# A change to a kernel

A Trainium2 kernel in Tile. Each change is traced through the code before it is run; then its result is given, and at the end why.

## The inputs

From the reference program:

~~~python
D_MODEL = 1024
BATCH = 1
SEQ = 512
DEPTH = 2
N_A_LAYERS = DEPTH // 2
N_B_LAYERS = DEPTH - N_A_LAYERS
N_DENSE_FFN = (DEPTH + 1) // 2
N_MOE_FFN = DEPTH // 2
S5_GROUP = 16
S5_GROUPS = D_MODEL // S5_GROUP
S5_STATE = 64
S5_DT_MIN = 1e-3
S5_DT_MAX = 1e-1
MLA_HEADS = 8
QK_NOPE = 128
QK_ROPE = 64
V_DIM = 128
Q_LORA = 256
KV_LORA = 128
ROPE_THETA = 10000.0
Q_BLOCK = 128
FFN_DIM = 2816
N_EXPERTS = 8
TOP_K = 2
EXPERT_DIM = 3584
ROUTE_BLOCK = 128
ALPHA = (2.0 * DEPTH) ** 0.25
BETA = (8.0 * DEPTH) ** -0.25
LN_EPS = 1e-5
RMS_EPS = 1e-6
kernel_name = 'yoco_s5_mla_moe_deepnorm'
~~~

The reference program's inputs, by name, type and shape:

~~~text
x: float32 [1, 512, 1024]
s5_lam_re: float32 [1, 64, 64]
s5_lam_im: float32 [1, 64, 64]
s5_log_step: float32 [1, 64]
s5_b_re: float32 [1, 64, 64, 16]
s5_b_im: float32 [1, 64, 64, 16]
s5_c_re: float32 [1, 64, 16, 64]
s5_c_im: float32 [1, 64, 16, 64]
s5_d: float32 [1, 1024]
s5_w_glu: float32 [1, 1024, 2048]
mla_q_w_a: float32 [1, 1024, 256]
mla_q_norm: float32 [1, 256]
mla_q_w_b: float32 [1, 256, 1536]
mla_o_w: float32 [1, 1024, 1024]
kv_w_a: float32 [1024, 192]
kv_norm: float32 [128]
kv_w_b: float32 [128, 2048]
ffn_w_in: float32 [1, 1024, 5632]
ffn_w_out: float32 [1, 2816, 1024]
moe_router: float32 [1, 1024, 8]
moe_w_in: float32 [1, 8, 1024, 7168]
moe_w_out: float32 [1, 8, 3584, 1024]
ln_g: float32 [2, 2, 1024]
ln_b: float32 [2, 2, 1024]
~~~

## The kernel

This version passes the check below. Parts that the changes do not touch are left out, as marked.

~~~python
import math
from contextlib import ExitStack
import concourse.bass as bass
import concourse.tile as tile
from concourse import mybir
F = mybir.dt.float32
R = mybir.dt.float32r
H = mybir.dt.float16
I32 = mybir.dt.int32
AF = mybir.ActivationFunctionType
OP = mybir.AluOpType
AX = mybir.AxisListType
D = 1024
KD = 8
SEQ = 512
TT = 4
G, NP, GC = 64, 64, 16
L = 8
NJ = SEQ // L
FFN = 2816
NF = FFN // 128
HEADS = 8
NE = 8
ED = 3584
# ... lines 25 to 30 stand in the diff
LAST = RANKS[-1]
TAIL = 10
WAIT = 4
LNE = 400
STEPS = [s.split() for s in "S0,m0 S1,Q0 m1,Q1,S2,m2 r0,e0 Q2,S3,m3 e1,Q3,,r2 n2 n3".split(",")]
MOE = [rc for ph in PLAN for rc in sorted(((r, c) for c in range(NCH) for r in ph),
       key=lambda rc: ((rc[1] + 0.5) * (1 - TAIL / NCH if ph == PLAN[-1] and rc[0] != LAST else 1), -rc[1]))]
# ... lines 38 to 46 left out
MLA_ORDER = "O0 R0 s0 s0 O1 R1 s1 s0 s1 O2 R2 s2 s1 s2 T0 O3 R3 s3 s2 s3 p0 T1 s3 g0 a0 T2 a1 A0 T3 a2 A1 r0 a3 q0 A2 r1 v0 q1 v1 t0 A3 r2 v2 t1 q2 r3 k0 v3 t2 q3 t3"
GLU_ORDER = "M0 c2 E0 s0 M1 M2 E1 s1 s0 s1 s0 s1 T0 E2 s2 s2 T1 M3 E3 s2 s3 s3 s3 a0 T2 T3 a1 b0 c4 c3 b1"
# ... lines 49 to 57 left out
class Stream:
# ... lines 59 to 62 left out
    def load(self, upto, alloc=None):
        while self.loaded < min(upto, len(self.chunks)):
            i = self.loaded
            dst = alloc() if alloc else self.k.big.tile([128, 2048], F, name="raw", tag="r8", bufs=6)
# ... lines 67 to 71 left out
    def convert(self, upto, alloc=None, scale=None):
        nc = self.k.nc
        while self.split < min(upto, len(self.chunks)):
# ... lines 75 to 96 left out
    def get(self, i, ahead=True):
        self.convert(i + (2 if ahead else 1))
        self.load(i + (4 if ahead else 3))
        return self.out.pop(i)
class Kernel:
# ... lines 102 to 106 left out
    def pool(self, name, side, **kw):
        p = self.tc.alloc_tile_pool(name=name, bufs=1, side=side, **kw)
        self.pools.append(p)
        return p
    def close(self):
        for p in reversed(self.pools):
            if not p._released:
                p.release()
# ... lines 115 to 117 left out
    def consts(self):
        nc = self.nc
        p = self.cp = self.pool("consts", "left")
        jp = p.tile([128, 128], I32, name="jp")
        nc.gpsimd.iota(jp, pattern=[[1, 128]], base=0, channel_multiplier=-1)
        self.ident = p.tile([128, 128], F, name="ident")
        nc.vector.tensor_scalar(self.ident, jp, 0.0, None, op0=OP.is_equal)
        self.identr = p.tile([128, 128], R, name="identr")
        nc.vector.tensor_scalar(self.identr, jp, 0.0, None, op0=OP.is_equal)
        self.identh = p.tile([128, 128], H, name="identh")
        nc.vector.tensor_scalar(self.identh, jp, 0.0, None, op0=OP.is_equal)
        self.maskr = p.tile([128, 128], R, name="maskr")
        nc.vector.tensor_scalar(self.maskr, jp, 0.0, NEG, op0=OP.is_gt, op1=OP.mult)
        self.before = p.tile([128, 128], H, name="before")
        nc.vector.tensor_scalar(self.before, jp, 0.0, None, op0=OP.is_gt)
        self.ones = p.tile([128, 128], H, name="ones")
        nc.vector.memset(self.ones, 1.0)
        self.sm = self.pool("small", "left")
    def small(self, shape, name, dtype=F, bufs=4):
        return self.sm.tile(shape, dtype, name=name, tag=name, bufs=bufs)
    def rsqrt(self, vs, mul, add):
        V = self.nc.vector
# ... lines 140 to 143 left out
        for v, h, y, t in w:
            V.tensor_scalar(y.bitcast(I32), h.bitcast(I32), -0.5, RSQRT, op0=OP.mult, op1=OP.add)
        for _ in range(3):
# ... lines 147 to 164 left out
    def ln(self, x, sums, t=None, by=1.0):
        V = self.nc.vector
        m = self.ln_sq(x, sums)
        if t is not None:
# ... lines 169 to 171 left out
        if t is None:
# ... lines 173 to 176 left out
        if t is None:
# ... lines 178 to 181 left out
    def ln_sq(self, x, sums):
        nc = self.nc
        V = nc.vector
# ... lines 185 to 187 left out
        else:
            V.tensor_reduce(nm, sums, axis=AX.X, op=OP.add)
# ... lines 190 to 193 left out
    def ln_norm(self, ms, by=1.0):
        nc = self.nc
        rs = self.rsqrt([ss for _, _, ss in ms], 1.0 / D, 1e-5 * by * by)
        nbs = [self.small([128, 1], "ln_nb") for _ in ms]
        for (x, nm, ss), r, nb in zip(ms, rs, nbs):
            nc.vector.tensor_mul(nb, nm, r)
        for (x, nm, ss), r, nb in zip(ms, rs, nbs):
            nc.scalar.activation(x, x, AF.Identity, scale=r, bias=nb)
# ... lines 202 to 220 left out
    def warm(self, n):
        p = self.bank("warm").rearrange("p (a b) -> p a b", a=4)
        for _ in range(n):
            self.nc.tensor.matmul(p, self.identr, self.identr[:, None].to_broadcast([128, 4, 128]), start=True, stop=True)
    def mm3(self, out, lh, ll, rh, rl, first, last, **kw):
        mm = self.nc.tensor.matmul
        mm(out, lh, rh, start=first, stop=False, **kw)
        mm(out, lh, rl, start=False, stop=False, **kw)
        mm(out, ll, rh, start=False, stop=last, **kw)
# ... lines 230 to 234 left out
    def glu_mms(self, acc, tt, kp, w):
        ts = slice(tt * 128, (tt + 1) * 128)
        for j in range(2):
            k = 2 * kp + j
            o = k % 4 * 512
            self.mm3(acc, self.xh[:, k, ts], self.xl[:, k, ts], w[0][:, o:o + 512], w[1][:, o:o + 512], k == 0, k == KD - 1)
    def glu_quarter(self, q, st, before=None):
        acc = [self.bank("glu") for _ in range(TT)]
# ... lines 243 to 251 left out
    def glu_last(self, st):
        ws = [st.out.pop(i) for i in (6, 7)]
        first = {}
        ln, acc = {}, {}
        room = self.slot("room", F)
# ... lines 257 to 287 left out
    def ffn_chunks(self):
        w = self.A["ffn_w_in"][0].rearrange("(k p) (v f) -> p k v f", p=128, v=2)
        c = []
        for f in range(NF):
            c.append([(w[:, :, v, f * 128:(f + 1) * 128], v * 1024, (v + 1) * 1024,
                       lambda d: d.rearrange("p (k f) -> p k f", k=KD)) for v in range(2)])
# ... lines 294 to 300 left out
    def ffn_f(self, f, w, t0, t1):
# ... lines 302 to 305 left out
        for v, p in enumerate((pg, pu)):
            for k in range(KD):
                c = slice(v * 1024 + k * 128, v * 1024 + (k + 1) * 128)
                self.mm3(p, wh[:, c], wl[:, c], self.xh[:, k, t0:t1], self.xl[:, k, t0:t1], k == 0, k == KD - 1)
# ... lines 310 to 312 left out
        if f // 2 not in self.h:
            h = self.slot("ffh", low=f >= 16).rearrange("p (f a t) -> p f a t", a=2, f=4)
# ... lines 315 to 319 left out
    def wf(self):
        w = self.wp.tile([128, 2, 2048], H, name="wf", tag="wf", bufs=2)
        return w[:, 0], w[:, 1]
    def slot(self, name, dtype=H, low=False):
        shape = [128, 4096 if dtype == H else 2048]
        if low:
            return self.sl.tile(shape, dtype, name=name, tag="s8", bufs=2)
        return self.sp.tile(shape, dtype, name=name, tag="s8", bufs=9)
    def pair(self):
        w = self.slot("wp")
        return w[:, :2048], w[:, 2048:]
    def ffn_out(self, st, ahead):
        nchunk = NF // 2
        acc = [[self.bank() for _ in range(2)] for _ in range(TT)]
        for c in range(nchunk - 2):
# ... lines 335 to 338 left out
            ahead(c)
# ... lines 340 to 351 left out
    def residual(self, tt, acc, t=None):
# ... lines 353 to 377 left out
    def mla_setup(self):
        nc = self.nc
        mp = self.mp = self.pool("mla", "left")
# ... lines 381 to 389 left out
    def mla_room(self):
        self.ch, self.cl = (t.rearrange("p (k t) -> p k t", k=4) for t in self.pair())
        self.qa = [t.rearrange("p (k t) -> p k t", k=4) for t in self.pair()]
        self.nt = self.slot("nt", F)
        self.rq = [self.slot("rq", F, low=True) for _ in range(2)]
    def mla_a(self, tt, wa):
# ... lines 396 to 398 left out
        for k in range(KD):
            for c0, c1, n, base in ((0, 192, 192, 0), (192, 448, 256, 768)):
                wh, wl = wa[k // 4]
                o = base + (k % 4) * n
                self.mm3(p[:, c0:c1], self.xh[:, k, ts], self.xl[:, k, ts], wh[:, o:o + n], wl[:, o:o + n],
                         k == 0 and c0 == 0, k == KD - 1, skip_group_check=True)
# ... lines 405 to 424 left out
    def mla_a2(self, tt, n4):
# ... lines 426 to 432 left out
        nc.vector.tensor_sub(self.cl[:, :, ts], pv, self.ch[:, :, ts])
    def mla_rope_q(self, tt, w):
# ... lines 435 to 438 left out
        for k in range(2):
            self.mm3(p, self.ch[:, k, ts], self.cl[:, k, ts], wh[:, k * 512:(k + 1) * 512],
                     wl[:, k * 512:(k + 1) * 512], k == 0, k == 1)
        r = self.rq[tt % 2]
        q4, t2 = (r[:, i * 512:(i + 1) * 512].rearrange("p (h v n) -> p h v n", h=HEADS, v=2) for i in range(2))
# ... lines 444 to 448 left out
        nc.vector.tensor_mul(t2, sw, sin)
        nc.vector.tensor_mul(q4, p4, cos)
        P.tensor_add(q4, q4, t2)
    def mla_rope_s(self, tt):
        nc = self.nc
        r = self.rq[tt % 2]
        qs = r[:, 1024:1536].bitcast(H).rearrange("p (h v n) -> p h v n", h=HEADS, v=2)
# ... lines 456 to 458 left out
    def mla_rope_t(self, tt):
        nc = self.nc
        ts = slice(tt * 128, (tt + 1) * 128)
        for hf in range(2):
            pt = self.ps.tile([128, 512], H, name="ps", tag="ps", bufs=8)
            qs = self.rq[tt % 2][:, 1024:1536].bitcast(H)
# ... lines 465 to 468 left out
    def mla_v(self, tt, w):
        nc = self.nc
        ts = slice(tt * 128, (tt + 1) * 128)
        for hg in range(2):
# ... lines 473 to 475 left out
            self.mm3(p, self.ch[:, 2, ts], self.cl[:, 2, ts], w[0][:, hs], w[1][:, hs], True, True)
            self.parts(vh[:, tt], vl[:, tt], p, 1.0 / WS)
    def mla_qk(self, h, wq, wk):
        nc = self.nc
        out = self.slot("qk")[:, :2048].rearrange("p (a t) -> p a t", a=4)
        p = [self.bank() for _ in range(2)]
        for k in range(2):
            s = slice(k * 1024 + h * 128, k * 1024 + (h + 1) * 128)
            self.mm3(p[0], wq[0][:, s], wq[1][:, s], self.ch[:, k], self.cl[:, k], k == 0, k == 1)
        s = slice(h * 128, h * 128 + 128)
        self.mm3(p[1], wk[0][:, s], wk[1][:, s], self.ch[:, 2], self.cl[:, 2], True, True)
# ... lines 487 to 492 left out
    def mla_scores(self, h, qb, qk):
# ... lines 494 to 502 left out
        mm(p[:, :n], qa, self.cl[:, 3, :n], start=False, stop=True)
        return p
    def mla_soft(self, qb, p):
# ... lines 506 to 508 left out
        nc.vector.tensor_reduce(nm, p[:, :n], axis=AX.X, op=OP.max, negate=True)
# ... lines 510 to 551 left out
    def mla(self, st):
        nc = self.nc
        c0 = self.c_mla
        X = self.X
        ln, acc, n4, w = {}, {}, {}, {}
        self.tp.release()
# ... lines 558 to 571 left out
        room = [self.slot("room", F)]
# ... lines 573 to 592 left out
        def val(tt):
            if not self.v:
                for hg in range(2):
                    t = self.slot("v1") if hg else self.big.tile([128, 4096], H, name="v0", tag="r8", bufs=6)
# ... lines 597 to 613 left out
        pt = self.slot("pt", low=True)
        self.pt = [pt[:, :2048], pt[:, 2048:]]
        del pt
        ep = self.pool("softmax", "left")
# ... lines 618 to 621 left out
        part = {}
        def out_part(tt, c):
            if tt not in part:
                part[tt] = [self.bank() for _ in range(2)]
            self.out_mms(part[tt], (self.xh[:, 2 * c:2 * c + 2], self.xl[:, 2 * c:2 * c + 2]), tt, wo[c], c == 0, c == 3)
        for h in range(HEADS + 1):
            if h == HEADS:
                qk = self.qa = self.ch = self.cl = None
# ... lines 630 to 645 left out
            for qb in range(TT):
                if h < HEADS:
                    p = self.mla_scores(h, qb, qk)
                if h:
                    low = self.mla_pt(qb)
                soft = [m for m in soft if next(m)]
                if h:
                    low()
# ... lines 654 to 670 left out
        ep.release()
        wo.append(st.out.pop(c0 + 9))
        self.route_setup()
        room = self.slot("room", F)[:, :D]
# ... lines 675 to 694 left out
        wo.clear()
        self.route_l(2)
        self.route_t(3)
        self.route_l(3)
        self.route_x(3)
        self.dump("x3", X)
    def route_setup(self):
# ... lines 702 to 708 stand in the diff
        if tt == 0:
            self.nc.sync.dma_start(self.XD[SEQ:], self.X[:, 0])
    def route_t(self, tt):
        nc = self.nc
        x = self.X[:, tt]
        xt = self.x3t[:, tt % 2]
        for hf in range(2):
# ... lines 716 to 724 left out
    def route_l(self, tt):
        nc = self.nc
        if self.lg is None:
# ... lines 728 to 730 left out
        for k in range(KD):
            nc.tensor.matmul(lg[:, tt * NE:(tt + 1) * NE], xt[:, k], self.wr[:, k], start=k == 0, stop=k == KD - 1)
    def route_x(self, tt):
        nc = self.nc
        x = self.X[:, tt]
        nc.scalar.activation(self.xfh[:, tt], x, AF.Copy, scale=XS)
        nc.vector.scalar_tensor_tensor(self.xfl[:, tt], x, XS, self.xfh[:, tt], op0=OP.mult, op1=OP.subtract)
    def route(self, lg):
        nc = self.nc
        p = self.rp
        V = nc.vector
        bc = lambda a, s: a.to_broadcast(s)
# ... lines 743 to 751 stand in the diff
        def t2(name, n=TT):
            return p.tile([128, n], F, name=name)
        ev = self.iof[:, :NE]
        em = p.tile([128, NE], F, name="em")
        V.tensor_scalar(em, ev, -64.0, None, op0=OP.add)
        emb = bc(em[:, None, :], s3)
        lt = t3("lt")
        V.tensor_copy(lt, lg[:, :TT * NE].rearrange("p (t e) -> p t e", t=TT))
        m0, m1, l2 = t2("f0"), t2("f1"), t3("l2")
        M = p.tile(s3, H, name="M")
        V.tensor_reduce(m0, lt, axis=AX.X, op=OP.max)
        V.tensor_tensor(l2, lt, bc(m0[:, :, None], s3), op=OP.is_equal)
        V.scalar_tensor_tensor(l2, l2, -3.0e38, lt, op0=OP.mult, op1=OP.add)
        V.tensor_reduce(m1, l2, axis=AX.X, op=OP.max)
        V.tensor_tensor(M, lt, bc(m1[:, :, None], s3), op=OP.is_ge)
        mc = p.tile([128, TT + 1, NE], H, name="mc")
        with nc.allow_low_precision("small integers"):
            V.tensor_reduce(mc[:, TT], M.rearrange("p t e -> p e t"), axis=AX.X, op=OP.add)
        pc = self.bank()
        nc.tensor.matmul(pc[:, 0:NE], self.ones, mc[:, TT], start=True, stop=True)
# ... lines 772 to 777 left out
        s88 = [128, NE, NE]
        key = t2("key", NE)
        V.scalar_tensor_tensor(key, pc[:, :NE], 8.0, ev, op0=OP.mult, op1=OP.subtract)
        gt = p.tile(s88, F, name="gt")
        V.tensor_tensor(gt, bc(key[:, None, :], s88), bc(key[:, :, None], s88), op=OP.is_gt)
        rk = t2("rk", NE)
        V.tensor_reduce(rk, gt, axis=AX.X, op=OP.add)
        rh = p.tile(s88, F, name="rh")
        V.tensor_tensor(rh, bc(rk[:, None, :], s88), bc(ev[:, :, None], s88), op=OP.is_equal)
        tmp = p.tile(s88, F, name="tmp88")
        V.tensor_mul(tmp, rh, bc(ev[:, None, :], s88))
        ordf = t2("ordf", NE)
        V.tensor_reduce(ordf, tmp, axis=AX.X, op=OP.add)
        self.order = p.tile([128, NE], I32, name="order")
        V.tensor_copy(self.order, ordf)
        pm = t3("pm")
        V.scalar_tensor_tensor(pm, pp[:, :TT * NE].rearrange("p (t e) -> p t e", t=TT), 1.0, M, op0=OP.add, op1=OP.mult)
        self.pr = p.tile([128, TT, NE], F, name="pr")
        s4 = [128, TT, NE, NE]
        t4 = p.tile(s4, F, name="t4")
# ... lines 798 to 823 stand in the diff
            self.gs = p.tile([128, 2 * NE], F, name="gs")
            yield
            m, oh = [], []
            cur = lt
            for i in range(2):
                mi = t2(f"m{i}")
                V.tensor_reduce(mi, cur, axis=AX.X, op=OP.max)
                eq = t3(f"eq{i}")
                V.tensor_tensor(eq, cur, bc(mi[:, :, None], s3), op=OP.is_equal)
                V.tensor_mul(eq, eq, emb)
                ix = t2(f"ix{i}")
                V.tensor_reduce(ix, eq, axis=AX.X, op=OP.min)
                o = t3(f"oh{i}")
                V.tensor_tensor(o, emb, bc(ix[:, :, None], s3), op=OP.is_equal)
# ... lines 838 to 840 left out
                if i == 0:
                    cur = t3("lb")
                    V.scalar_tensor_tensor(cur, o, -3.0e38, lt, op0=OP.mult, op1=OP.add)
            d = t2("gd")
            V.tensor_sub(d, m[1], m[0])
            e = t2("ge")
            nc.scalar.activation(e, d, AF.Exp)
            g = [t2("g0"), t2("g1")]
# ... lines 849 to 852 left out
            t = t3("tg")
            self.G = t3("Gd")
            V.tensor_mul(self.G, oh[0], bc(g[0][:, :, None], s3))
            V.tensor_mul(t, oh[1], bc(g[1][:, :, None], s3))
            V.tensor_add(self.G, self.G, t)
            aux = self.aux = p.tile([128, TT, NE, 5], H, name="aux")
# ... lines 859 to 861 left out
            V.tensor_mul(t4, bc(rh[:, None], s4), bc(self.G[:, :, None, :], s4))
            V.tensor_reduce(t, t4, axis=AX.X, op=OP.add)
# ... lines 864 to 870 left out
            free = p.tile([128, 2], F, name="free")
            nc.gpsimd.iota(free[:, 0:1], pattern=[[1, 1]], base=SEQ, channel_multiplier=1,
                           allow_small_or_imprecise_dtypes=True)
            V.tensor_scalar(free[:, 1:2], free[:, 0:1], -1.0, None, op0=OP.mult)
            yield
            self.free = free
        return keep, late
# ... lines 878 to 884 stand in the diff
        yield
        wt = self.hp.tile([128, 3], F, name="wt", tag="wt", bufs=2)
        for s0 in range(0, cap, 128):
            n = min(128, cap - s0)
            ps = self.gbank()
            for tt in range(TT):
                nc.tensor.matmul(ps[:n, :5], sel[:, tt, s0:s0 + n], self.aux[:, tt, r], start=tt == 0, stop=tt == TT - 1)
            j = 2 * r + (s0 > 0)
            w = wt[:n]
            V.tensor_scalar(w[:, 0:1], ps[:n, 1:2], self.free[:n, 1:2], self.free[:n, 0:1], op0=OP.mult, op1=OP.add)
            V.tensor_add(w[:, 1:2], w[:, 0:1], ps[:n, 0:1])
            V.tensor_reduce(w[:, 2:3], ps[:n, 2:5], axis=AX.X, op=OP.add)
            V.tensor_copy(self.at[:n, j:j + 1], w[:, 1:2])
# ... lines 898 to 911 stand in the diff
        yield
        t = self.xep.tile([128, 2 * KD * max(CAPS)], H, name="xe", tag="xe", bufs=4)[:, :2 * KD * cap]
        t = t.rearrange("p (a k s) -> p a k s", a=2, k=KD)
        n = min(512 // cap, 4)
        for part, x in enumerate((self.xfh, self.xfl)):
            for k0 in range(0, KD, n):
                k1 = min(k0 + n, KD)
                p = self.gbank()
                for k in range(k0, k1):
                    for tt in range(TT):
                        nc.tensor.matmul(p[:, (k - k0) * cap:(k - k0 + 1) * cap], x[:, tt, k * 128:(k + 1) * 128],
                                         sel[:, tt, :cap], start=tt == 0, stop=tt == TT - 1)
                pv = p[:, :(k1 - k0) * cap].rearrange("p (k s) -> p k s", s=cap)
                if share and (part + k0 // n) % 2:
                    nc.vector.tensor_copy(t[:, part, k0:k1], pv)
                else:
                    nc.scalar.activation(t[:, part, k0:k1], pv, AF.Copy)
                if k1 == KD and part:
                    self.xe[r] = (t[:, 0], t[:, 1])
# ... lines 931 to 937 stand in the diff
        while self.nload < min(upto, 3 * NE * NCH):
# ... lines 939 to 952 stand in the diff
        if i >= NE * NCH:
            return
        raw = self.mraw.pop((i, part))
        if part == 0:
            w = self.wp.tile([128, 2, 2, KD * CH], H, name="wi", tag="wf", bufs=2)
            w = [w[:, 0], w[:, 1]]
            w += [self.op.tile([128, 2 * D], H, name=n, tag=n, bufs=3) for n in ("woh", "wol")]
# ... lines 960 to 962 left out
        nc.scalar.activation(hi, raw, AF.Copy, scale=WS)
        self.mlo.append((3 * i + part, lo, raw, hi))
    def moe_lo(self):
        if self.mlo:
            n, lo, raw, hi = self.mlo.pop(0)
            self.nc.vector.scalar_tensor_tensor(lo, raw, WS, hi, op0=OP.mult, op1=OP.subtract)
            self.moe_load(n + 7)
# ... lines 970 to 976 stand in the diff
        for v in range(2):
            for k in range(KD):
                s = slice(k * CH + ft * 128, k * CH + (ft + 1) * 128)
                self.mm3(p[:, v * cap:(v + 1) * cap], wih[:, v, s], wil[:, v, s], xh[:, k], xl[:, k],
                         k == 0, k == KD - 1)
        sg = self.hp.tile([128, max(CAPS)], F, name="hs", tag="hs", bufs=3)[:, :cap]
        h = self.hp.tile([128, max(CAPS)], F, name="hf", tag="hf", bufs=3)[:, :cap]
        nc.scalar.activation(sg, p[:, :cap], AF.Silu, scale=1.0 / (WS * XS))
        nc.vector.scalar_tensor_tensor(h, p[:, cap:2 * cap], HS / (WS * XS), sg, op0=OP.mult, op1=OP.mult)
        hh = self.hp.tile([128, max(CAPS)], H, name="hh", tag="hh", bufs=5)[:, :cap]
        hl = self.hp.tile([128, max(CAPS)], H, name="hl", tag="hl", bufs=5)[:, :cap]
        nc.vector.tensor_copy(hh, h)
        nc.vector.tensor_sub(hl, h, hh)
# ... lines 990 to 996 stand in the diff
            n = 2 if direct else 3
            self.y[r] = self.py.tile([128, n, 512], F, name=f"y{n}", tag=f"y{n}", bufs=1)
        y = self.y[r]
        for ft in range(2):
            hh, hl = self.mh.pop((i, ft))
            first, last = c == 0 and ft == 0, c == NCH - 1 and ft == 1
            if direct:
                for hf in range(2):
                    s = slice(ft * D + hf * 512, ft * D + (hf + 1) * 512)
                    self.mm3(y[:cap, hf], hh, hl, woh[:, s], wol[:, s], first, last)
                continue
            for dt in range(KD):
                b, o = divmod(dt, 3)
                s = slice(ft * D + dt * 128, ft * D + (dt + 1) * 128)
# ... lines 1011 to 1023 stand in the diff
            for hf in range(2):
                nc.scalar.activation(yr[:cap, hf * 512:(hf + 1) * 512], y[:cap, hf], AF.Identity,
                                     scale=self.gs[:cap, 2 * r:2 * r + 1])
            self.moe_add(r, 0, yr)
            return
        ys = self.hp.tile([128, 3, 512], F, name="ys", tag="ys", bufs=1)
        for b in range(3):
            n = (2 if b == 2 else 3) * cap
            nc.scalar.activation(ys[:, b, :n], y[:, b, :n], AF.Copy)
# ... lines 1033 to 1039 stand in the diff
            yr = self.hp.tile([128, D], F, name="yr", tag="yr", bufs=2)
            for hf in range(2):
                p = self.gbank()
                for i in range(4):
                    b, o = divmod(hf * 4 + i, 3)
                    nc.tensor.transpose(p[:n, i * 128:(i + 1) * 128], ys[:, b, o * cap + s0:o * cap + s0 + n], self.ident)
                j = 2 * r + (s0 > 0)
                nc.scalar.activation(yr[:n, hf * 512:(hf + 1) * 512], p[:n], AF.Identity, scale=self.gs[:n, j:j + 1])
                if hf:
                    self.moe_add(r, s0, yr)
                yield
# ... lines 1051 to 1058 stand in the diff
        v = self.va = self.xep.tile([128, KD * max(CAPS)], F, name="va", tag="xe", bufs=4)[:cap, :D]
        nc.gpsimd.indirect_dma_start(out=v, out_offset=None, in_=self.XD,
                                     in_offset=bass.IndirectOffsetOnAxis(ap=self.at[:cap, 2 * LAST:2 * LAST + 1], axis=0))
        nc.gpsimd.tensor_scalar(v, v, ALPHA, None, op0=OP.mult)
        sums, nm, ss, nb, sc = (self.hp.tile([128, TT], F, name="sum_" + n) for n in "abcde")
        self.sums = ss
        for _ in range(WAIT):
            yield
        def norm(tt, cut):
            if cut:
                nc.scalar.activation(acc[tt], acc[tt], AF.Identity, scale=sc[:, tt:tt + 1], bias=nb[:, tt:tt + 1])
            else:
                nc.gpsimd.tensor_scalar(acc[tt], acc[tt], sc[:, tt:tt + 1], nb[:, tt:tt + 1], op0=OP.mult, op1=OP.add)
# ... lines 1072 to 1081 left out
        def root(t0):
            c = slice(t0, t0 + 2)
            rs, = self.rsqrt([ss[:, c]], 1.0 / D, 1e-5)
            V.tensor_mul(nb[:, c], nm[:, c], rs)
# ... lines 1086 to 1088 left out
            end(tt, 0)
        self.ends = [lambda: end(2, LNE), lambda: end(3, LNE)]
        for step in STEPS:
            for f, tt in step:
                {"S": first, "m": mean, "Q": second, "r": root, "e": early, "n": lambda t: norm(t, 1)}[f](int(tt))
            yield
    def moe(self, late):
# ... lines 1096 to 1102 stand in the diff
                pass
        for part in range(3):
            self.moe_conv(0, part)
            self.moe_lo()
# ... lines 1107 to 1113 stand in the diff
        steps = [2 * (NCH * len(ph) - 1) for ph in PLAN]
        done = [0] * len(PLAN)
        at = [0] * len(PLAN)
        rows = []
        def fill(i, ft):
            p = phase[min(i, tot - 1)]
            for _ in range(2 if i > others else ft):
                if rows and next(rows[0], True) is True:
                    rows.pop(0)
            at[p] += 1
            if p == len(PLAN) - 1 and (rows or i <= others + 1):
                at[p] -= 1
                return
            if p == len(PLAN) - 1:
                steps[p] = pieces[p]
            while work[p] and done[p] * steps[p] < pieces[p] * at[p]:
                done[p] += 1
# ... lines 1131 to 1138 stand in the diff
                rows.append(self.where(RANKS[0]))
            if i < tot:
                self.moe_conv(i + 1, 1)
                self.moe_lo()
                self.moe_in(i, 0)
                self.moe_conv(i + 1, 2)
                self.moe_lo()
# ... lines 1146 to 1153 left out
            if i > 0:
                self.moe_out(i - 1)
                r, c = MOE[i - 1]
                if c == NCH - 1 and r != LAST:
                    self.moe_y(r)
                    if r in self.ys:
                        rows.append(self.moe_rows(r))
                    if r == RANKS[0]:
                        rows += [self.where(q) for q in RANKS[1:]]
        for w in [rows] + work:
            for g in w:
                list(g)
    def finish(self):
# ... lines 1167 to 1173 stand in the diff
        v = self.va
        sums = self.small([128, 2], "res_s")[:cap]
        for hf in range(2):
            c = slice(hf * 512, (hf + 1) * 512)
            V.scalar_tensor_tensor(v[:, c], y[:cap, hf], self.gs[:cap, 2 * LAST:2 * LAST + 1], v[:, c], op0=OP.mult, op1=OP.add,
                                   accum_out=sums[:, hf:hf + 1])
        m = self.ln_sq(v, sums)
        self.ends[0]()
        self.ln_norm([m])
        self.ends[1]()
        self.ln_gb(v)
        nc.gpsimd.indirect_dma_start(out=self.out.rearrange("b s d -> (b s) d"),
                                     out_offset=bass.IndirectOffsetOnAxis(ap=self.at[:cap, 2 * LAST:2 * LAST + 1], axis=0), in_=v, in_offset=None)
        def check(c, ss):
            n = ss.shape[0]
            ok = self.small([128, TT], "ok")[:n, :ss.shape[1]]
            V.tensor_scalar(ok, ss, 3.0e38, None, op0=OP.is_lt)
            V.tensor_scalar(bad[:n, c], ok, -1.0, 1.0, op0=OP.mult, op1=OP.add)
        V.tensor_copy(bad[:, TT + 1:], self.over)
        check(slice(0, TT), self.sums)
        check(slice(TT, TT + 1), m[2])
        ps = self.gbank()
# ... lines 1196 to 1204 stand in the diff
        reg = nc.values_load(flag[0:1, 0:1], min_val=0, max_val=1,
                             skip_runtime_bounds_check_because="the result of a comparison")
        with tc.If(reg > 0):
            p = self.pool("general", "right")
            ps = self.pool("general_ps", None, space=bass.MemoryType.PSUM)
            X = self.X
            xt = p.tile([128, KD, 512], F, name="gxt")
# ... lines 1212 to 1216 left out
            def weights(src, c=slice(0, 512), t=None):
                t = p.tile([128, 512], F, name="gw0", tag="gw0", bufs=2) if t is None else t
                nc.sync.dma_start(t[:, c], src)
                return t
            def tile(name, *shape):
                return p.tile([128, *shape], F, name=name, tag=name, bufs=1)
# ... lines 1223 to 1233 left out
            def norm(rows, layer, which):
# ... lines 1235 to 1237 left out
                for tt in range(TT):
                    sums = self.small([128, 1], "fin_s")
                    V.tensor_reduce(sums, rows[:, tt], axis=AX.X, op=OP.add)
                    list(self.ln(rows[:, tt], sums))
            def gated(w_in, w_out, nf, gate):
                wi = w_in.rearrange("(k p) (v f) -> p k v f", p=128, v=2)
                wo = w_out.rearrange("(f p) d -> p f d", p=128)
                with tc.For_i(0, nf, 1) as f:
                    w = tile("gw", KD, 2, 128)
# ... lines 1247 to 1250 left out
                    b = [bank() for _ in range(2)]
                    for v in range(2):
                        for k in range(KD):
                            mm(b[v], w[:, k, v], xt[:, k], start=k == 0, stop=k == KD - 1)
# ... lines 1255 to 1257 left out
                    for tt in range(TT):
                        for hf in range(2):
# ... lines 1260 to 1262 left out
                            if gate is None:
# ... lines 1264 to 1277 left out
            for c in (slice(0, 512), slice(512, 1024)):
                b = [[bank() for _ in range(TT)] for _ in range(2)]
                for k in range(KD):
                    for v in range(2):
                        w = weights(wg[k // 2, k % 2, :, :, v, c])
                        for tt in range(TT):
                            mm(b[v][tt], xt[:, k, tok(tt)], w, start=k == 0, stop=k == KD - 1)
# ... lines 1285 to 1297 left out
            b = [bank() for _ in range(TT)]
            for k in range(KD):
                w = weights(A["kv_w_a"][k * 128:(k + 1) * 128], slice(0, 192))
                weights(A["mla_q_w_a"][0, k * 128:(k + 1) * 128], slice(192, 448), w)
                for tt in range(TT):
                    mm(b[tt][:, :448], xt[:, k, tok(tt)], w[:, :448], start=k == 0, stop=k == KD - 1)
# ... lines 1304 to 1336 left out
            b = [bank() for _ in range(TT)]
# ... lines 1338 to 1347 left out
            for h in range(HEADS):
# ... lines 1349 to 1364 left out
                for qb in range(TT):
# ... lines 1366 to 1373 left out
                    V.tensor_reduce(nm, e[:, :n], axis=AX.X, op=OP.max, negate=True)
# ... lines 1375 to 1386 left out
            for c in (slice(0, 512), slice(512, 1024)):
                b = [bank() for _ in range(TT)]
                for k in range(KD):
                    w = weights(A["mla_o_w"][0, k * 128:(k + 1) * 128, c])
                    for tt in range(TT):
                        mm(b[tt], xt[:, k, tok(tt)], w, start=k == 0, stop=k == KD - 1)
# ... lines 1393 to 1397 left out
            wr = tile("gwr", KD, NE)
            nc.sync.dma_start(wr, A["moe_router"][0].rearrange("(k p) e -> p k e", p=128))
            lt, eq, oh, G = (tile("gl" + n, TT, NE) for n in "abcd")
            for tt in range(TT):
                b = bank()
                for k in range(KD):
                    mm(b[:, :NE], xt[:, k, tok(tt)], wr[:, k], start=k == 0, stop=k == KD - 1)
                V.tensor_copy(lt[:, tt], b[:, :NE])
            em = tile("gem", NE)
            V.tensor_scalar(em, self.iof[:, :NE], -64.0, None, op0=OP.add)
            s3 = [128, TT, NE]
            emb = em[:, None, :].to_broadcast(s3)
            m, ix, g = ([tile(f"g{n}{i}", TT) for i in range(2)] for n in ("m", "ix", "g"))
            for i in range(2):
                V.tensor_reduce(m[i], lt, axis=AX.X, op=OP.max)
                V.tensor_tensor(eq, lt, m[i][:, :, None].to_broadcast(s3), op=OP.is_equal)
                V.tensor_mul(eq, eq, emb)
                V.tensor_reduce(ix[i], eq, axis=AX.X, op=OP.min)
                if i == 0:
                    V.tensor_tensor(oh, emb, ix[0][:, :, None].to_broadcast(s3), op=OP.is_equal)
# ... lines 1418 to 1423 left out
            V.tensor_mul(G, oh, g[0][:, :, None].to_broadcast(s3))
            V.tensor_tensor(oh, emb, ix[1][:, :, None].to_broadcast(s3), op=OP.is_equal)
            V.tensor_mul(oh, oh, g[1][:, :, None].to_broadcast(s3))
# ... lines 1427 to 1433 left out
            ps.release()
            p.release()
    def s5_loads(self):
# ... lines 1437 to 1450 left out
        self.bz = self.big.tile([128, 2 * 16 * 64 + GC], F, name="s5_bz", tag="r8", bufs=6)
        nc.gpsimd.memset(self.bz, 0.0)
        self.cin = self.big.tile([128, 2048], F, name="cin", tag="r8", bufs=6).rearrange(
# ... lines 1454 to 1460 left out
        for q in range(2):
            t = self.wp.tile([128, 4096], F, name="xj", tag="wf", bufs=2)[:NJ].rearrange("j (t d) -> j t d", t=L)
# ... lines 1463 to 1467 left out
    def s5_params(self):
        nc = self.nc
        V = nc.vector
# ... lines 1471 to 1479 left out
        def expm1(x, nm):
# ... lines 1481 to 1489 left out
            V.tensor_scalar(s.bitcast(I32), n, 127.0, 8388608.0, op0=OP.add, op1=OP.mult)
# ... lines 1491 to 1548 left out
    def s5_phases(self, mag):
        P = self.nc.gpsimd
        t = self.s5_tile("pt", (128, 2, 32))
        c = self.wp2 = self.s5_tile("wp", (128, 9, 4, 32))
# ... lines 1553 to 1573 left out
    def s5_decay(self):
        self.dec = self.big.tile([128, 32, NJ], F, name="dec", tag="r8", bufs=6)
        self.nc.scalar.activation(self.dec, self.m8[:, :, None].to_broadcast([128, 32, NJ]), AF.Copy)
        self.nc.vector.memset(self.dec[:, :, 0:1], 0.0)
    def s5_e(self, eng, h):
        E = self.big.tile([128, 2, 16, NJ], F, name="s5_E", tag="r8", bufs=6)
# ... lines 1580 to 1585 left out
    def power(self, eng, i, h):
        return (self.pwp if eng is self.nc.vector else self.pw)[:, i, :, h * 16:h * 16 + 16]
    def cmul(self, eng, dst, x, cf, g0, g1, conj=False, one=None):
        n = x.shape[3]
        step = min(g1 - g0, 512 // n)
        cr = cf[:, 0, None, :, None]
        ci = cf[:, 2:4] if conj else cf[:, 1:3]
        nm = "s5_ctv" if eng is self.nc.vector else "s5_ctp"
        for g in range(g0, g1, step):
            s = slice(g, g + step)
            sh = [128, 2, step, n]
            if eng is self.nc.vector:
# ... lines 1598 to 1603 left out
            if n >= 64 and eng is self.nc.vector:
# ... lines 1605 to 1608 left out
            eng.tensor_mul(dst[:, :, s], xs, cr[:, :, s].to_broadcast(sh))
# ... lines 1610 to 1613 left out
    def s5_u(self):
        nc = self.nc
        xg = self.big.tile([128, 2048], F, name="s5_xg", tag="r8", bufs=6)[:NJ]
# ... lines 1617 to 1632 left out
    def s5_a(self, eng, h):
        A = self.wp.tile([128, 2, 16, L * GC], F, name="s5_A", tag="wf", bufs=2)
# ... lines 1635 to 1644 left out
        V = nc.vector
# ... lines 1646 to 1675 left out
        V = self.nc.vector
# ... lines 1677 to 1682 left out
        for part in range(2):
# ... lines 1684 to 1686 left out
        V = self.nc.vector
        hs = slice(h * 16, h * 16 + 16)
        dec = self.dec[:, hs].rearrange("p g j -> p (g j)")
        for part in range(2):
# ... lines 1691 to 1697 left out
        for part in range(2):
# ... lines 1699 to 1713 left out
    def s5_dd(self):
        V = self.nc.vector
        p = self.r2
        eye = p.tile([128, 2 * GC], F, name="s5_eye")
        V.tensor_reduce(eye, self.ident.rearrange("p (q c) -> p c q", q=4), axis=AX.X, op=OP.add)
# ... lines 1719 to 1737 left out
    def s5_k(self, h):
# ... lines 1739 to 1741 left out
        K = self.big.tile([128, 2, 4, 128], F, name="s5_K", tag="r8", bufs=6)
        for v in range(2):
            b = self.bank()
            for k in range(4):
# ... lines 1746 to 1749 left out
                own, late = ([[self.bz[:, part * 1024 + pr * 64 + sh:part * 1024 + pr * 64 + sh + 64]
# ... lines 1751 to 1755 left out
                for part in range(2):
                    for w in range(2):
                        mm(o[w][:, GC:], late[w][part], O[w][:, part, :128 - GC], start=False, stop=False,
# ... lines 1759 to 1789 left out
    def s5_xt(self, h):
        t = self.big.tile([128, 2, 4, 512], H, name="xt", tag="r8", bufs=6)
# ... lines 1792 to 1809 left out
    def run(self):
# ... lines 1811 to 1822 left out
        self.wp = self.pool("w", "right")
        self.big = self.pool("big", "left")
        if phases != "moe":
# ... lines 1826 to 1854 left out
            self.r2.release()
# ... lines 1856 to 1875 left out
            self.pt.release()
            self.ps.release()
# ... lines 1878 to 1880 left out
            self.r3.release()
            self.s5_xt(1)
            self.X = self.pool("x", "left").tile([128, TT, D], F, name="X")
            nc.sync.dma_start(self.X, self.A["x"][0].rearrange("(t p) d -> p t d", p=128))
            self.gbp = self.pool("gb", "left")
            self.tp = self.pool("glu_t", "left")
# ... lines 1887 to 1897 left out
            self.r1.release()
            self.load_gb(0, 0, nc.sync)
            self.sl = self.pool("s8_low", "right")
# ... lines 1901 to 1903 left out
            def ahead(kp):
                if kp == 2:
                    st.load(10, lambda: self.slot("raw", F))
                    st.convert(8, alloc=self.pair)
            self.glu_quarter(2, st, ahead)
# ... lines 1909 to 1916 left out
            self.sp.release()
        else:
            self.X = self.pool("x", "left").tile([128, TT, D], F, name="X")
            self.gbp = self.pool("gb", "left")
            self.mp = self.pool("mla", "left")
            self.sl = self.pool("s8_low", "right")
# ... lines 1923 to 1930 left out
                self.route_x(tt)
            self.x3t = None
            self.sp.release()
        if phases == "dense":
            return self.close()
        self.rp = self.pool("route", "left")
        keep, late = self.route(self.lg)
# ... lines 1938 to 1945 stand in the diff
        self.xep = self.pool("xe", "left")
# ... lines 1947 to 1963 stand in the diff
_INS = ['x', 's5_lam_re', 's5_lam_im', 's5_log_step', 's5_b_re', 's5_b_im', 's5_c_re', 's5_c_im',
        's5_d', 's5_w_glu', 'mla_q_w_a', 'mla_q_norm', 'mla_q_w_b', 'mla_o_w', 'kv_w_a', 'kv_norm', 'kv_w_b',
        'ffn_w_in', 'ffn_w_out', 'moe_router', 'moe_w_in', 'moe_w_out', 'ln_g', 'ln_b']
_OUTS = [((1, 512, 1024), 'float32')]
def rope_table():
    import numpy as np
    inv = np.float32(10000.0) ** (-np.arange(0, 64, 2, dtype=np.float32) / np.float32(64))
    ang = np.arange(SEQ, dtype=np.float32)[:, None] * inv[None, :]
    return np.stack([np.cos(ang), -np.sin(ang), np.sin(ang)], axis=1).astype(np.float32)
# ... lines 1973 to 1987 left out
~~~

## The check

Each version is built for the chip and then run in the instruction-level simulator with its race detector on. The run must end, and the outputs must be finite and agree with the reference within bounds. A version can fail by a data race, a semaphore race, a deadlock, NaN or inf, wrong values, a read of memory that it has not written, or a refusal by the build. The simulator fills memory that was never written with NaN and refuses most reads of bytes that still belong to an earlier tile. Tile gives a tile its slot at its first write; tiles of one tag take their slots in the order in which the code first writes them, while other ready work may be reordered; a deadlock over slots is found when the kernel is built.

## Change 1, to the kernel above

~~~diff
--- before.py
+++ after.py
@@ -25,6 +25,7 @@
 CH = 256
 NCH = ED // CH
 CAPS = (168, 152, 144, 136, 132, 128, 124, 120)
+CLOSE = (160, 148, 136, 132, 128, 128, 116, 112)
 PLAN = ((4,), (0, 7), (1, 6), (3,), (2, 5))
 DUE = ((0, 7), (1, 6), (3, 2), (5,), ())
 RANKS = [r for ph in PLAN for r in ph]
@@ -702,7 +703,8 @@
         nc = self.nc
         self.wr = self.mp.tile([128, KD, NE], F, name="wr")
         nc.sync.dma_start(self.wr, self.A["moe_router"][0].rearrange("(k p) e -> p k e", p=128))
-        self.xfh, self.xfl = (self.slot(n, H, low=True).rearrange("p (t d) -> p t d", t=TT) for n in ("xfh", "xfl"))
+        self.xf = [self.slot(n, H, low=True) for n in ("xfh", "xfl")]
+        self.xfh, self.xfl = (t.rearrange("p (t d) -> p t d", t=TT) for t in self.xf)
         self.x3t = self.slot("x3t", F).rearrange("p (b k t) -> p b k t", b=2, k=KD)
     def keep_x(self, tt):
         self.nc.sync.dma_start(self.XD[tt * 128:(tt + 1) * 128], self.X[:, tt])
@@ -743,9 +745,10 @@
         self.iof = p.tile([128, 256], F, name="iof")
         nc.gpsimd.iota(self.iof, pattern=[[1, 256]], base=0, channel_multiplier=0,
                        allow_small_or_imprecise_dtypes=True)
-        self.capb = p.tile([128, NE], F, name="capb")
+        self.capb = p.tile([128, 2, NE], F, name="capb")
         for r in range(NE):
-            V.memset(self.capb[:, r:r + 1], float(CAPS[r]))
+            V.memset(self.capb[:, 0, r:r + 1], float(CAPS[r]))
+            V.memset(self.capb[:, 1, r:r + 1], float(CLOSE[r]))
         s3 = [128, TT, NE]
         def t3(name):
             return p.tile(s3, F, name=name)
@@ -798,26 +801,36 @@
         V.tensor_mul(t4, bc(rh[:, None], s4), bc(pm[:, :, None, :], s4))
         V.tensor_reduce(self.pr, t4, axis=AX.X, op=OP.add)
         cnt = t2("cnt", NE)
+        cr = t2("cr", NE)
+        self.close_fit = p.tile([128, 1], I32, name="close_fit")
+        self.flag = p.tile([128, 1], I32, name="flag")
         def keep():
             V.tensor_copy(cnt, pc[:, :NE])
+        def fit():
+            V.tensor_mul(tmp, rh, bc(pc[:, None, :NE], s88))
+            V.tensor_reduce(cr, tmp, axis=AX.X, op=OP.add)
+            gtc, n = t2("gtc", NE), t2("gtn", 1)
+            V.tensor_tensor(gtc, cr, self.capb[:, 1], op=OP.is_gt)
+            V.tensor_reduce(n, gtc, axis=AX.X, op=OP.add)
+            V.tensor_scalar(self.close_fit, n, 0.0, None, op0=OP.is_equal)
+        self.fit = fit
         def late():
-            tmp2 = p.tile(s88, F, name="tmp88b")
-            V.tensor_mul(tmp2, rh, bc(cnt[:, None, :], s88))
-            cr = t2("cr", NE)
-            V.tensor_reduce(cr, tmp2, axis=AX.X, op=OP.add)
-            V.tensor_tensor(cr, cr, self.capb, op=OP.is_gt)
+            p = self.lp
+            t3 = lambda name: p.tile(s3, F, name=name)
+            t2 = lambda name, n=TT: p.tile([128, n], F, name=name)
+            gtc = t2("gtc2", NE)
+            V.tensor_tensor(gtc, cr, self.capb[:, 0 if self.caps is CAPS else 1], op=OP.is_gt)
             self.over = t2("over", 1)
-            V.tensor_reduce(self.over, cr, axis=AX.X, op=OP.add)
+            V.tensor_reduce(self.over, gtc, axis=AX.X, op=OP.add)
             two = t2("two", 1)
             V.tensor_reduce(two, mc[:, TT], axis=AX.X, op=OP.add)
             V.tensor_scalar(two, two, float(2 * TT), None, op0=OP.is_gt)
             V.tensor_add(self.over, self.over, two)
-            cl = t2("cl", 1)
-            V.tensor_reduce(cl, tmp2[:, LAST], axis=AX.X, op=OP.add)
+            cl = cr[:, LAST:LAST + 1]
             V.tensor_scalar(two, cl, 1.0, None, op0=OP.is_lt)
             V.tensor_add(self.over, self.over, two)
-            self.empty = p.tile([128, CAPS[LAST]], H, name="empty")
-            V.tensor_scalar(self.empty, self.iof[:, :CAPS[LAST]], cl, None, op0=OP.is_ge)
+            self.empty = p.tile([128, self.caps[LAST]], H, name="empty")
+            V.tensor_scalar(self.empty, self.iof[:, :self.caps[LAST]], cl, None, op0=OP.is_ge)
             self.first = t2("first")
             V.tensor_scalar(self.first, self.pr[:, :, LAST], 1.0, None, op0=OP.is_equal)
             self.at = p.tile([128, 2 * NE], I32, name="at")
@@ -878,7 +891,7 @@
     def where(self, r):
         nc = self.nc
         V = nc.vector
-        cap = CAPS[r]
+        cap = self.caps[r]
         sel = self.hp.tile([128, TT, max(CAPS)], H, name="selw", tag="selw", bufs=1)
         for tt in range(TT):
             self.one_hot(nc.gpsimd, r, tt, sel)
@@ -898,14 +911,14 @@
             V.tensor_scalar(self.gs[:n, j:j + 1], w[:, 2:3], (ALPHA if r == LAST else 1.0) / (GS * WS * HS), None, op0=OP.mult)
         yield
     def one_hot(self, eng, r, tt, sel):
-        cap = CAPS[r]
+        cap = self.caps[r]
         eng.tensor_scalar(sel[:, tt, :cap], self.iof[:, 1:cap + 1], self.pr[:, tt, r:r + 1], None, op0=OP.is_equal)
         if r == LAST:
             self.nc.vector.scalar_tensor_tensor(sel[:, tt, :cap], self.empty, self.first[:, tt:tt + 1], sel[:, tt, :cap],
                                                 op0=OP.mult, op1=OP.add)
     def dispatch(self, r, share=False):
         nc = self.nc
-        cap = CAPS[r]
+        cap = self.caps[r]
         sel = self.hp.tile([128, TT, max(CAPS)], H, name="sel", tag="sel", bufs=2)
         for tt in range(TT):
             self.one_hot(nc.vector, r, tt, sel)
@@ -931,7 +944,7 @@
                 yield
     def gbank(self):
         return self.pg.tile([128, 512], F, name="gu", tag="gu", bufs=3)
-    def moe_load(self, upto):
+    def moe_load(self, upto, ahead=False):
         nc = self.nc
         wi = self.A["moe_w_in"][0].rearrange("e (k p) (v f) -> p e k v f", p=128, v=2)
         wo = self.A["moe_w_out"][0].rearrange("e (f p) d -> p e f d", p=128)
@@ -939,14 +952,18 @@
             i, part = divmod(self.nload, 3)
             r, c = MOE[i]
             e = self.ereg[r]
-            t = self.big.tile([128, 2048], F, name="mraw", tag="r8", bufs=6)
+            if ahead:
+                t = self.ahead[part]
+            else:
+                t = self.big.tile([128, 2048], F, name="mraw", tag="r8", bufs=6)
             if part < 2:
                 nc.sync.dma_start(t.rearrange("p (k f) -> p k f", k=KD),
                                   wi[:, bass.ds(e, 1), :, part, c * CH:(c + 1) * CH].rearrange("p o k f -> p (o k) f"))
             else:
                 nc.sync.dma_start(t.rearrange("p (f d) -> p f d", d=D),
                                   wo[:, bass.ds(e, 1), 2 * c:2 * c + 2].rearrange("p o f d -> p (o f) d"))
-            self.mraw[i, part] = t
+            if not ahead:
+                self.mraw[i, part] = t
             self.nload += 1
     def moe_conv(self, i, part):
         nc = self.nc
@@ -970,7 +987,7 @@
     def moe_in(self, i, ft):
         nc = self.nc
         r, c = MOE[i]
-        cap = CAPS[r]
+        cap = self.caps[r]
         wih, wil = self.mw[i][:2]
         xh, xl = self.xe[r]
         p = self.gbank()
@@ -990,7 +1007,7 @@
         self.mh[i, ft] = (hh, hl)
     def moe_out(self, i):
         r, c = MOE[i]
-        cap = CAPS[r]
+        cap = self.caps[r]
         woh, wol = self.mw.pop(i)[2:]
         direct = cap <= 128
         if c == 0:
@@ -1011,13 +1028,13 @@
                 self.mm3(y[:, b, o * cap:(o + 1) * cap], woh[:, s], wol[:, s], hh, hl, first and o == 0, last,
                          skip_group_check=True)
     def moe_add(self, r, s0, yr):
-        n = min(128, CAPS[r] - s0)
+        n = min(128, self.caps[r] - s0)
         j = 2 * r + (s0 > 0)
         self.nc.gpsimd.indirect_dma_start(out=self.XD, out_offset=bass.IndirectOffsetOnAxis(ap=self.at[:n, j:j + 1], axis=0),
                                           in_=yr[:n], in_offset=None, compute_op=OP.add)
     def moe_y(self, r):
         nc = self.nc
-        cap = CAPS[r]
+        cap = self.caps[r]
         y = self.y.pop(r)
         if cap <= 128:
             yr = self.hp.tile([128, D], F, name="yr", tag="yr", bufs=2)
@@ -1033,7 +1050,7 @@
         self.ys[r] = ys
     def moe_rows(self, r):
         nc = self.nc
-        cap = CAPS[r]
+        cap = self.caps[r]
         ys = self.ys.pop(r)
         for s0 in range(0, cap, 128):
             n = min(128, cap - s0)
@@ -1051,8 +1068,8 @@
     def moe_sum(self):
         nc = self.nc
         V = nc.vector
-        cap = CAPS[LAST]
-        acc = [self.slot("acc", F, low=True).rearrange("p (t d) -> p t d", t=2) for _ in range(2)]
+        cap = self.caps[LAST]
+        acc = [t.bitcast(F).rearrange("p (t d) -> p t d", t=2) for t in self.xf]
         acc = [a[:, t] for a in acc for t in range(2)]
         for tt in range(TT):
             nc.gpsimd.dma_start(acc[tt], self.XD[tt * 128:(tt + 1) * 128])
@@ -1096,7 +1113,8 @@
         nc = self.nc
         tot = len(MOE)
         self.mraw, self.mw, self.mh, self.ys, self.mlo, self.y = {}, {}, {}, {}, [], {}
-        self.nload = 0
+        self.nload = 2
+        self.mraw = {(0, part): self.ahead[part] for part in range(2)}
         self.moe_load(6)
         for r in PLAN[0]:
             for _ in self.dispatch(r, True):
@@ -1107,7 +1125,7 @@
         self.moe_conv(1, 0)
         work = [[g for r in due for g in [self.dispatch(r)]] for due in DUE]
         work[-1].append(self.moe_sum())
-        pieces = [sum(1 + 2 * -(-KD // min(512 // CAPS[r], 4)) for r in due) for due in DUE]
+        pieces = [sum(1 + 2 * -(-KD // min(512 // self.caps[r], 4)) for r in due) for due in DUE]
         pieces[-1] = 21
         others = max(i for i in range(tot) if MOE[i][0] != LAST)
         phase = [p for p, ph in enumerate(PLAN) for _ in range(NCH * len(ph))]
@@ -1131,8 +1149,6 @@
                 if next(work[p][0], True) is True:
                     work[p].pop(0)
                     done[p] -= 1
-            if p == len(DUE) - 2 and not any(work[:-1]):
-                self.xfh = self.xfl = None
         for i in range(tot + 1):
             if i == NCH:
                 rows.append(late())
@@ -1167,7 +1183,7 @@
         nc = self.nc
         V = nc.vector
         p = self.hp
-        cap = CAPS[LAST]
+        cap = self.caps[LAST]
         bad = p.tile([128, TT + 2], H, name="bad")
         V.memset(bad, 0.0)
         y = self.y.pop(LAST)
@@ -1196,9 +1212,7 @@
         nc.tensor.matmul(ps[:, :TT + 2], self.ones, bad, start=True, stop=True)
         nb = p.tile([128, 1], F, name="nb")
         V.tensor_reduce(nb, ps[:, :TT + 2], axis=AX.X, op=OP.add)
-        flag = self.rp.tile([128, 1], I32, name="flag")
-        V.tensor_scalar(flag, nb, 0.0, None, op0=OP.is_gt)
-        return flag
+        V.tensor_scalar(self.flag, nb, 0.0, None, op0=OP.is_gt)
     def general(self, flag):
         nc, tc, A = self.nc, self.tc, self.A
         V, mm = nc.vector, nc.tensor.matmul
@@ -1938,8 +1952,25 @@
         self.ereg = [nc.values_load(self.order[0:1, r:r + 1], engines=[mybir.EngineType.SP], min_val=0, max_val=NE - 1,
                                     skip_runtime_bounds_check_because="a sum of at most one index under 8")
                      for r in range(NE)]
-        keep()
+        self.ahead = [self.X[:, 2 * i:2 * i + 2].rearrange("p t d -> p (t d)") for i in range(2)]
+        self.nload = 0
+        self.moe_load(2, True)
+        self.fit()
+        close = nc.values_load(self.close_fit[0:1, 0:1], min_val=0, max_val=1,
+                               skip_runtime_bounds_check_because="the result of a comparison")
         self.ps.release()
+        with tc.If(close > 0) as cmp:
+            self.experts(CLOSE, late)
+        with cmp.Else():
+            self.experts(CAPS, late)
+        self.xf = self.xfh = self.xfl = None
+        self.sl.release()
+        self.wp.release()
+        self.general(self.flag)
+        self.close()
+    def experts(self, caps, late):
+        self.caps = caps
+        self.lp = self.pool("route2", "left")
         self.hp = self.pool("moe_h", "right")
         self.pg = self.pool("psG", None, space=bass.MemoryType.PSUM)
         self.py = self.pool("psY", None, space=bass.MemoryType.PSUM)
@@ -1947,17 +1978,14 @@
         self.xe = {}
         self.op = self.pool("moe_out", "left")
         self.moe(late)
-        flag = self.finish()
+        self.finish()
         self.va = None
         self.hp.release()
-        self.sl.release()
         self.op.release()
         self.xep.release()
         self.py.release()
         self.pg.release()
-        self.wp.release()
-        self.general(flag)
-        self.close()
+        self.lp.release()
 def body(tc, A, out, dev=None):
     with tc.manual_schedule():
         Kernel(tc, A, out, dev).run()
~~~

### Trace

1. The hunks in order.
   - `CLOSE` is a second table of eight capacities.
   - `self.xf` keeps the two `s8` tiles of `self.sl`; `xfh` and `xfl` become views of them.
   - `capb` becomes [128, 2, 8].
   - `route`: `cr`, `close_fit` and `flag` move to `rp`. `fit()` reads `pc`. `late()` takes its tiles from `self.lp` and its capacities from `self.caps`.
   - `where`, `one_hot`, `dispatch`, `moe_in`, `moe_out`, `moe_add`, `moe_y`, `moe_rows`, `finish` and `pieces` use `self.caps`.
   - `moe_load` gets `ahead`, which loads into halves of `self.X`.
   - `moe_sum`: `acc` is a bitcast of `self.xf`; the line that dropped `xfh`/`xfl` goes.
   - `finish` writes `self.flag`.
   - The tail: loads ahead, `fit`, a value load, `If`/`Else` over `self.experts(...)`, then releases and `general`.

2. `fit()`. `V.tensor_mul(tmp, rh, bc(pc[:, None, :NE], s88))` has one PSUM input (`pc`) and one SBUF input. The Trainium skill's PSUM page allows VectorE at most one tensor input from PSUM, so it is legal. `rh[:, r, e]` is `rk[e] == r`, so the sum over e gives the count of rank r. `tmp` was last read by the reduce into `ordf`, and Tile orders the overwrite after it. `fit` runs before `self.ps.release()`, so `pc` is still held. `keep` is no longer called, so `cnt` is never written, but its only reader (`tmp2` in `late`) went too. Closed.

3. `self.ahead`. Each half is `self.X[:, 2i:2i+2]`, 2 x 1024 = 2048 F per partition, the size of a raw chunk. `moe_load(2, True)` writes parts 0 and 1 of chunk 0, and `moe` starts with `self.nload = 2` and those views under keys (0, 0) and (0, 1). `moe_conv(0, part)` pops them under the same keys. The next load is i = 0, part 2, from `r8`. X's readers (such as `keep_x`, `route_t` and `route_x`) come earlier in the code, so Tile orders the overwrite. `experts` runs twice at build time and resets the dictionary each time. Closed.

4. `acc` over `self.xf`. Could `moe_sum` overwrite `xfh` before the last dispatch reads it? `DUE[3]` is (5,), done in phase 3, and `work[-1]` holds only `moe_sum`, stepped when p = 4. An H tile of 4096 elements is 8192 bytes, which is 2048 F, two rows of 1024. Dependencies follow the tile. Closed.

5. Pools. Left order is `rp`, `lp`, `xep`, `op`, released as `op`, `xep`, `lp`. Right is `wp`, `sl`, `hp`, with `hp` released in `experts` and `sl`, `wp` after the `Else`. `flag` is in `rp` and both branches write it before `general` reads it. Closed.

6. What the new capacities select. With CAPS, ranks 0 to 4 hold 168, 152, 144, 136, 132: all above 128. With CLOSE they hold 160, 148, 136, 132, 128. So rank 4 alone changes kind: `direct = cap <= 128` is now true for it. For PSUM, phase 0 is rank 4 alone on `y2`; phases 1, 2 and 4 pair one `y3` rank (0, 1, 2) with one `y2` rank (7, 6, 5); phase 3 is rank 3 on `y3`. The banks are 2 + 3 + 3 = 8. `pieces` for dispatch changes for no rank in DUE in kind: ranks 0 to 3 keep n = 3 and ranks 5 to 7 keep n = 4. The banks close; the timing of rank 4's output remains.

7. Question: when rank 4 takes the direct path, are `self.gs` and `self.at` written? The direct part of `moe_y` is

   `scale=self.gs[:cap, 2 * r:2 * r + 1]` and then `self.moe_add(r, 0, yr)`,

   which uses `self.at[:n, j:j + 1]` with j = 8. The writers of column 8 are in `where(4)`: `V.tensor_copy(self.at[:n, j:j + 1], w[:, 1:2])` and `V.tensor_scalar(self.gs[:n, j:j + 1], ...)`.

8. The loop by hand. RANKS[0] is 4, and phase 0 of `MOE` is (4, 0) to (4, 13).
   - i = 0 to 13: `late()` is not yet queued, so neither `gs` nor `at` exists as a tile in this branch.
   - i = 14 = NCH: `rows.append(late())`, then `rows.append(self.where(RANKS[0]))`. These only create generators. `moe_in(14, 0)` follows, and lines 1146 to 1153 are left out.
   - Still i = 14: `self.moe_out(13)`, `r, c = MOE[13]` = (4, 13), so c == NCH - 1 and `self.moe_y(4)` runs at once.

   Inside the loop, `rows` is stepped only in `fill`, by `range(2 if i > others else ft)`. `steps = 2 * (NCH * len(ph) - 1)` fits two fills per chunk, and `ft` is 0 or 1 as in `moe_in`, so about one row step falls in i = 14. Since `next(rows[0])` takes one segment, that step runs `late` to its first printed yield, right after `self.gs = p.tile(...)`.

9. How many steps would be needed? `late` has at least two printed yields, so at least three calls are needed to end it. `where(4)` then has a `yield` before `wt` is even allocated, and only the next call reaches the writes. That is at least five steps. The left-out lines would have to drain `rows` within i = 14, which contradicts the one-step pacing of `fill`.

10. Could `gs` or `at` hold anything else by then? The tiles are created by `p.tile(...)` in `late`; `at` is followed directly by `self.gs` and the yield, with no memset between. They are new tiles of `lp`, so no earlier writes count. Column 8 is read before any write in program order, and Tile orders a read only after writes traced earlier.

11. Why the earlier version avoided this: with cap 132, `moe_y(4)` only copied PSUM to `ys`, and `rows.append(self.moe_rows(r))` placed the reads of `gs` and `at` behind `late()` and `where(4)` in the same list. That ordering is lost for a direct rank 4. In the `Else` branch rank 4 has 132 and the order holds.

12. Remaining ranks. Rank 7 at 112 was direct before as well. `where(q)` for the others is queued at i = 14 and has phase 1's 28 chunks to run. No other rank changes kind.

13. Weighing. The read in the CLOSE branch is fixed by program order, on every schedule: the ScalarE scale comes from an unwritten `gs`, and the scatter index from an unwritten `at`. The simulator meets it if the counts fit CLOSE, whose sum 1060 against 1024 assignments is made for the data. NaN in the output would be only a later consequence. If the counts did not fit and the build said nothing, the branch would be skipped and the version would pass. The forecast is a read of never-written memory.

Verdict before the run: it reads memory that it has not written, or goes out of bounds (chance of passing: 9 in 100).

### Result

The version read memory that it had not written, or went out of bounds.

~~~text
RuntimeError: Attempt to read data for sbuf tensor gs_8668 (id: 735) accessed memory that's potentially conflicting with
  - e3_4864 (line 619, 
~~~

## Trying a fix

Steps 8 to 11 found it: `gs_8668` is read for rank 4 before `where(4)` writes column 8, so its bytes still belong to `e3_4864`; line 619 is that tile's, and the message is cut. The repair restores rank 4's deferred path through `CLOSE[4]`; no other rank changes kind.

~~~diff
--- before.py
+++ after.py
@@ -26,5 +26,5 @@
 NCH = ED // CH
 CAPS = (168, 152, 144, 136, 132, 128, 124, 120)
-CLOSE = (160, 148, 136, 132, 128, 128, 116, 112)
+CLOSE = (160, 148, 136, 132, 132, 128, 116, 112)
 PLAN = ((4,), (0, 7), (1, 6), (3,), (2, 5))
 DUE = ((0, 7), (1, 6), (3, 2), (5,), ())
~~~

At 132 rank 4 leaves `moe_y` with only a copy into `ys`, and `moe_rows(4)` follows `late()` and `where(4)` in `rows`, for `gs` and `at` alike. PSUM stays at 2 + 3 + 3 banks, and counts that fit 128 fit 132, so the closer branch is still taken. The risk is a later fault that the first one hid, in the loads into `X`, in `acc` over `self.xf` or in the traced `Else`. Passing is likelier than not. Chance of passing: 77 in 100.

The patched version passed the check.

The run confirms that rank 4's order was the fault and that nothing behind it fails the check; it was not run on a chip. The patch cures the fault. It gives up rank 4's direct path and its tighter capacity of 128, and leaves the other seven entries of `CLOSE`. Another place to mend is `moe_y` (not run): copy the direct output out of PSUM at once, because rank 7 needs the single `y2` tile from i = 16 on, and queue only the scaling and `moe_add` in `rows` behind `where(RANKS[0])`. The pass alone does not show which branch was taken, but the first message does: the simulator met a read that only the `CLOSE` branch makes too early, and counts that fit 128 fit 132.

## Why change 1 failed

A tile must be written before it is read. The check enforces this for most reads, this one included; the order of the read and the write comes from the code. Before the change, the capacity of 132 protected rank 4: `moe_y` touched neither `gs` nor `at`.

A chip would be harmed too: where the `CLOSE` branch is taken, nothing printed writes the scale or the scatter row indices before their use, so rank 4's output would be scaled and placed by leftover bytes (not run).

The trace in hindsight. Steps 7 to 10 decided it, and they hold. Steps 8 and 9 estimated the pace of `rows` partly from left-out calls of `fill`; the message confirms that `gs` was read too early. It also settles the doubt in step 13 whether the read would be met or the branch skipped: it was met. Step 1 is wrong in a detail that decides nothing: `cr` and `flag` were already tiles of `rp` and are only created earlier, and `close_fit` is new. The unwritten `at`, also named in steps 7 and 10, has the same cause; the message does not mention it, and the patched version has neither fault.

To carry over. When a table of sizes changes, compare each entry with every threshold that selects a code path. For an entry that crosses one, check that whatever the new path reads is written before that path runs, since the old path may have been queued behind the writers.
